# A change to a kernel

A Trainium2 kernel in raw Bass. Each change is traced through the code before it is run; then its result is given, and at the end why.

## The inputs

From the reference program:

~~~python
D_MODEL = 1024
BATCH = 1
SEQ = 512
DEPTH = 2
N_EVEN = (DEPTH + 1) // 2
N_ODD = DEPTH // 2
HEAD_DIM = 64
D_CONV_A = D_MODEL // 2
N_FOX_HEADS = (D_MODEL // 2) // HEAD_DIM
D_FOX = N_FOX_HEADS * HEAD_DIM
SHORT_CONV_WIDTH = 3
CONFORMER_CONV_WIDTH = 31
BLOCK_Q = 128
_FF_RAW = -(-8 * D_MODEL // 3)
D_FF = -(-_FF_RAW // 256) * 256
RMS_EPS = 1e-6
LN_EPS = 1e-5
OFF_GB = 0
OFF_GC = OFF_GB + D_CONV_A
OFF_XA = OFF_GC + D_CONV_A
OFF_Q = OFF_XA + D_CONV_A
OFF_K = OFF_Q + D_FOX
OFF_V = OFF_K + D_FOX
OFF_F = OFF_V + D_FOX
D_IN_EVEN = OFF_F + N_FOX_HEADS
N_A_LAYERS = DEPTH // 2
N_B_LAYERS = DEPTH - N_A_LAYERS
HG_EXPAND = 128
HG_HEADS = D_MODEL // HG_EXPAND
HG_DV = D_MODEL // HG_HEADS
HG_CHUNK = 32
ATT_HEAD_DIM = 64
ATT_Q_HEADS = D_MODEL // ATT_HEAD_DIM
ATT_KV_HEADS = 2
ATT_GROUP = ATT_Q_HEADS // ATT_KV_HEADS
WINDOW = 128
D_FF_2 = 2816
CONV_WIDTH = 3
EPS = 1e-6
F32 = jnp.float32
_drawn_inputs = setup_inputs
def setup_inputs(seed=0):
    out = dict(first_inputs(seed))
    for name, value in second_inputs(seed + 1).items():
        if name != "x":
            out[name + "_2"] = value
    return out
def setup_inputs(seed=0):
    import zlib
    import numpy as np
    out = dict(_drawn_inputs(seed))
    spreads = {}
    factors = {'b_pw1': 4.04,
     'ln_b': 4.315,
     'hg_norm_2': 6.962,
     'hg_lb_logits_2': 8.0,
     'hg_out_norm_2': 8.0,
     'kv_norm_2': 8.0,
     'attn_norm_2': 8.0,
     'attn_sinks_2': 8.0,
     'ffn_norm_2': 5.213,
     'ffn_conv_b_2': 8.0,
     'final_norm_2': 2.837}
    for name, (base, spread) in spreads.items():
        noise = np.random.default_rng([zlib.crc32(name.encode()), seed]).standard_normal(out[name].shape)
        drawn = base * np.exp(spread * noise) if base else spread * noise
        out[name] = __import__('jax').numpy.asarray(drawn.astype(out[name].dtype))
    for name, factor in factors.items():
        out[name] = (out[name] * factor).astype(out[name].dtype)
    return out
~~~

## The kernel

This version passes the check below. Parts that the changes do not touch are left out, as marked.

~~~python
from contextlib import ExitStack
import concourse.bass as bass
from concourse import mybir
F32 = mybir.dt.float32
F32R = mybir.dt.float32r
U32 = mybir.dt.uint32
ALU = mybir.AluOpType
ACT = mybir.ActivationFunctionType
AX_X = mybir.AxisListType.X
P = 128
T = 512
D = 1024
KC = D // P
TT = T // P
FF = 2816
FC = FF // P
FOX_HEADS, FOX_DIM = 8, 64
HG_HEADS = 8
SWA_HEADS, SWA_DIM, WINDOW = 16, 64, 128
SHORT_TAPS, LONG_TAPS, FFN_TAPS = 3, 31, 3
RMS_EPS, LN_EPS = 1e-6, 1e-5
LOW_ROW = 32
NEVER = -1e30
LEVELS = (1, 2, 4, 8, 16, 32, 64)
# ... lines 25 to 39 stand in the diff
    ("c_fq", 16), ("c_i", 8), ("c_g", 8), ("c_out", 8), ("c_ffn_in", 2 * FC), ("c_ffn_out", FC),
    ("d_kv", 2), ("d_q", 8), ("d_out", 8), ("d_ffn_in", 2 * FC), ("d_ffn_out", FC),
)
def starts(parts):
    at, out = 0, {}
    for name, n in parts:
        out[name] = at
        at += n
    return out, at
SLOT, N_SLOTS = starts(SLOT_PARTS)
VEC_PARTS = (
    ("mix_pre", 16), ("mix_post", 16), ("ffn_pre", 16), ("ffn_post", 16),
    ("w_forget", KC * FOX_HEADS), ("b_forget", 1), ("short_conv", SHORT_TAPS * 4),
    ("b_pw1", 16), ("w_dw", LONG_TAPS * KC), ("b_dw", KC), ("ln_g", KC), ("ln_b", KC), ("b_pw2", KC),
    ("hg_norm", KC), ("lb_logits", 2 * KC), ("hg_out_norm", 1), ("kv_norm", KC), ("attn_norm", KC),
    ("sinks", SWA_HEADS), ("ffn_norm_2", 2 * KC), ("ffn_conv_w", 2 * FFN_TAPS * FC), ("ffn_conv_b", 2 * FC),
    ("final_norm", KC),
)
VEC, N_VEC = starts(VEC_PARTS)
STATS = ("a_pre", "a_post", "a_fpre", "a_fpost", "b_pre", "b_post", "b_fpre", "b_fpost",
         "c_pre", "c_fpre", "d_pre", "d_fpre", "final")
DIRECT = ("b_var", "c_head")
ORDER = STATS[:5] + ("b_var",) + STATS[5:9] + ("c_head",) + STATS[9:]
SQ, _ = starts([(s, KC) for s in ORDER])
LATE = ("a_post", "a_fpost", "b_post", "b_fpost", "final")
ACC, _ = starts([(s, KC - 2 if s in LATE else KC - 1) for s in STATS])
POST, _ = starts([(s, DVE_NORMS) for s in LATE[:4]])
SUM, _ = starts([(s, 1) for s in STATS])
USED, _ = starts([(s, KC) for s in DIRECT])
RS, _ = starts([(s, HG_HEADS if s == "c_head" else 1) for s in ORDER])
SPLITS = ("a_pre", "a_gate", "a_fpre", "b_pre", "b_ln", "b_fpre", "c_pre", "c_out", "c_fpre", "d_kv", "d_q", "d_fpre")
SPLIT, _ = starts([(s, 4 if s == "a_gate" else KC) for s in SPLITS])
VALUE, _ = starts([("a_gate", 4), ("b_ln", KC), ("c_out", KC)])
TOK, _ = starts([(s, 1) for s in ("a_pre", "c_pre")])
RESID, _ = starts([(s, KC) for s in ("a_mix", "a_ffn", "b_mix", "b_ffn", "c_mix", "c_ffn", "d_mix", "d_ffn")])
NORMED, _ = starts([(s, KC - DVE_NORMS) for s in ("a_mix", "a_ffn", "b_mix", "b_ffn")])
MADE, _ = starts([(s, KC) for s in ("a_mix", "a_ffn", "b_mix", "b_ffn")])
# ... lines 77 to 106 stand in the diff
            return where.enter_context(nc.sbuf_tensor(name, shape, dt))
        def sem(name):
            return ctx.enter_context(nc.semaphore(name))
        h = sb("h", [P, KC, T], F32)
        with ExitStack() as one:
            m = sb("m", [P, KC, T], F32, one)
        u_hi = sb("u_hi", [P, KC, T], F32R)
        u_lo = sb("u_lo", [P, KC, T], F32R)
        with ExitStack() as landing:
            raw = sb("raw", [P, RING, D], F32, landing)
        w_lo = sb("w_lo", [P, RING, D], F32R)
        w_hi = sb("w_hi", [P, RING, D], F32R)
        sq = sb("sq", [P, 2, T], F32)
        ut = sb("ut", [P, 2, T], F32)
        acc = sb("acc", [P, T], F32)
# ... lines 122 to 124 left out
        ident = identity[:, :]
        ones = sb("ones", [P, P], F32)
# ... lines 127 to 130 left out
        with ExitStack() as fox:
# ... lines 132 to 140 left out
            with ExitStack() as early:
# ... lines 142 to 147 left out
            ident_r = sb("ident_r", [P, P], F32R, fox)
            select = sb("select", [P, FOX_HEADS, P], F32R, fox)
# ... lines 150 to 169 stand in the diff
                cq = sb("cq", [P, HG_HEADS, T], F32, qk)
                ck = sb("ck", [P, HG_HEADS, T], F32, qk)
# ... lines 172 to 174 left out
            cv = sb("cv", [P, TT, D], F32, hgrn)
# ... lines 176 to 186 left out
            ds_ = sb("ds", [P, 2, TT, 2, 2 * WINDOW], F32, swa)
# ... lines 188 to 191 left out
        with ExitStack() as ffn:
# ... lines 193 to 195 left out
        bank = [ctx.enter_context(nc.psum_tensor(f"bank{i}", [P, T], F32)) for i in range(8)]
        STAT, TOK_STAT = bank[4], bank[5]
        raw_landed = [sem(f"raw_landed{j}") for j in range(RING)]
        hi_ready, w_ready, slot_done = sem("hi_ready"), sem("w_ready"), sem("slot_done")
        x_landed = [sem(f"x_landed{c}") for c in range(KC)]
# ... lines 201 to 208 stand in the diff
        made_ready, normed_0, normed, h_ready = (sem(n) for n in ("made_ready", "normed_0", "normed", "h_ready"))
        out_full = sem("out_full")
        gate_ready, ht_ready, hh_ready, hid_ready = sem("gate_ready"), sem("ht_ready"), sem("hh_ready"), sem("hid_ready")
        gconv0_ready, gconv_ready = sem("gconv0_ready"), sem("gconv_ready")
        scaled_out, y_ready, yp_ready, y_stored = (sem(n) for n in ("scaled_out", "y_ready", "yp_ready", "y_stored"))
        a_evac, f_full, f_read, f_exp, f_ln, logf, c_ready = (sem(n) for n in (
            "a_evac", "f_full", "f_read", "f_exp", "f_ln", "logf", "c_ready"))
        gc_evac, gc_ready, z_ready, sconv = sem("gc_evac"), sem("gc_ready"), sem("z_ready"), sem("sconv")
        qk_evac, qkh_ready, qkl_ready, f_evac, c_high, c_low, zeroed, rounded = (sem(n) for n in ("qk_evac", "qkh_ready", "qkl_ready", "f_evac", "c_high", "c_low", "zeroed", "rounded"))
        tok_full, tok_ln, tok_ready = sem("tok_full"), sem("tok_ln"), sem("tok_ready")
        scores_ready, max_ready, exp_ready, inv_ready, p_ready = (sem(n) for n in (
# ... lines 220 to 227 stand in the diff
            "level_full", "level_kept", "upd", "pv_part", "far_full", "far_kept", "co_full", "co_evac", "cg_mul"))
        d_kv_evac, d_vt_full, d_kv_ready, dk_low, d_q_evac, dq_high, dq_low = (sem(n) for n in (
            "d_kv_evac", "d_vt_full", "d_kv_ready", "dk_low", "d_q_evac", "dq_high", "dq_low"))
        ds_full, ds_ready, ds_max, ds_m, ds_nm, ds_exp, ds_sink, ds_den, ds_p = (sem(n) for n in (
            "ds_full", "ds_ready", "ds_max", "ds_m", "ds_nm", "ds_exp", "ds_sink", "ds_den", "ds_p"))
        dpt_full, dpt_ready, do_ready, doh_ready, dol_ready = (sem(n) for n in (
            "dpt_full", "dpt_ready", "do_ready", "doh_ready", "dol_ready"))
        def col(name, i=0, n=1):
            return vec[:, VEC[name] + i:VEC[name] + i + n]
        def window_bank(n, e):
            return bank[4 + 2 * e + n // 2][:, 2 * WINDOW * (n % 2):2 * WINDOW * (n % 2 + 1)]
        def rows_of(e):
            return slice(64 * e, 64 * e + 64)
        def window_small(c):
            at = 32 * (c % 2)
            return tuple(small[:, at + 8 * i:at + 8 * i + 8] for i in range(4))
        def pre_gain(split, c):
            name, at = {"a_pre": ("mix_pre", 0), "b_pre": ("mix_pre", KC), "c_pre": ("hg_norm", 0), "d_kv": ("kv_norm", 0),
                        "d_q": ("attn_norm", 0), "a_fpre": ("ffn_pre", 0), "b_fpre": ("ffn_pre", KC),
                        "c_fpre": ("ffn_norm_2", 0), "d_fpre": ("ffn_norm_2", KC)}[split]
            return col(name, at + c)
# ... lines 249 to 255 stand in the diff
        def ffn_full(eng, l, n):
            half, c = n // 4, n % 4
            if c < 3:
                eng.wait_ge(out_full, FULL[l] + 3 * half + c + 1)
            else:
                eng.wait_ge(slot_done, SLOT[f"{l}_ffn_out"] + HALF * (half + 1))
# ... lines 262 to 264 left out
        def _(sp):
            def load(s, j, n):
                sp.dma_start(raw[:, j, :], weights[n]).then_inc(raw_landed[j], 16)
            def load_x(c):
                sp.dma_start(h[:, c, :], x_t[:, c, :]).then_inc(x_landed[c], 16)
            sp.dma_start(vec[:, 0:KC], vectors[:, 0:KC]).then_inc(gain_landed, 16)
            load(0, 0, 0)
            load_x(0)
            load(1, 1, 1)
            for c in range(1, KC):
                load_x(c)
            load(2, 2, 2)
            sp.dma_start(vec[:, KC:], vectors[:, KC:]).then_inc(vec_landed, 16)
            load(3, 3, 3)
# ... lines 279 to 292 stand in the diff
                else:
                    sp.wait_ge(y_ready, DVE_LAST.index(c) + 1)
                sp.dma_start(out_t[:, c, :], m[:, c, :]).then_inc(y_stored, 16)
            sp.wait_ge(y_stored, 16 * KC)
        @block.gpsimd
        def _(pool):
            def low_part(s, j):
                pool.wait_ge(hi_ready, s + 1)
                pool.tensor_tensor(w_lo[:, j, :], raw[:, j, :], w_hi[:, j, :].bitcast(F32), ALU.subtract)\
                    .then_inc(w_ready, 1)
            def low_parts(a, b):
                if b - a >= RING:
                    with pool.Fori(0, (b - a) // RING) as i:
                        for n in range(RING):
                            low_part(RING * i + a + n, (a + n) % RING)
                for s in range(b - (b - a) % RING, b):
                    low_part(s, s % RING)
            def norm_output(stat):
                pool.wait_ge(rs_ready, RS[stat] + 1)
# ... lines 312 to 352 stand in the diff
            norm_output("b_fpost")
            low_parts(SLOT["c_fq"] + AHEAD - 1, N_SLOTS)
# ... lines 355 to 359 left out
        def _(pe):
            def product(out, wh, wl, xh, xl, start, stop):
                pe.matmul(out, wh, xh, start=start, stop=False)
                pe.matmul(out, wh, xl, start=False, stop=False)
                return pe.matmul(out, wl, xh, start=False, stop=stop)
            def weight(part, j, k, n=P):
                return part[:, j, k * n:(k + 1) * n]
            def chunk(s, i, out, xh, xl, ready=None, ks=range(KC)):
                j = s % RING
                pe.wait_ge(w_ready, s + RING * i + 1)
                for k in ks:
                    if ready:
                        ready(k)
                    last = product(out, weight(w_hi, j, k), weight(w_lo, j, k), xh[:, k, :], xl[:, k, :],
                                   k == 0, k == KC - 1)
                if ks[-1] == KC - 1:
                    last.then_inc(slot_done, 1)
            def two_chunks(s, outs, xh, xl, ready, ready_hi=None):
                pe.wait_ge(w_ready, s + 2)
                for k in range(KC):
# ... lines 380 to 389 left out
                    for e in range(2):
                        j = (s + e) % RING
                        last = product(outs[e][:, :], weight(w_hi, j, k), weight(w_lo, j, k), xh[:, k, :], xl[:, k, :],
# ... lines 393 to 395 left out
            def token_major(s, banks, first, final, free=None):
                j = s % RING
                pe.wait_ge(w_ready, s + 1)
                for t in range(TT):
                    if free:
                        free(t)
                    for k in range(2):
                        xs = slice(t * P, (t + 1) * P)
                        kk = 2 * first + k
                        last = product(banks[t][:, :], u_hi[:, kk, xs], u_lo[:, kk, xs],
# ... lines 406 to 408 left out
            def mean_square(name):
                if name in LATE:
                    pe.wait_ge(acc_ready, ACC[name] + KC - 2)
                    pe.matmul(STAT[:, :], ones[:, :], acc[:, :], start=True, stop=False)
                    pe.wait_ge(sq_ready, SQ[name] + KC)
                    pe.matmul(STAT[:, :], ones[:, :], sq[:, (KC - 1) % 2, :], start=False, stop=True).then_inc(sum_full, 1)
                else:
                    pe.wait_ge(acc_ready, ACC[name] + KC - 1)
                    pe.matmul(STAT[:, :], ones[:, :], acc[:, :], start=True, stop=True).then_inc(sum_full, 1)
                if name in TOK:
                    for t in range(TT):
                        last = pe.matmul(TOK_STAT[:, t:t + 1], acc[:, t * P:(t + 1) * P], ones[:, 0:1], start=True, stop=True)
                    last.then_inc(tok_full, 1)
# ... lines 422 to 521 left out
            def attend(hd, between):
                r = slice(64 * (hd % 2), 64 * (hd % 2) + 64)
                pe.wait_ge(p_ready, 4 * hd + 4)
                for kt in range(TT):
                    for qb in range(kt, TT):
                        last = pe.transpose(bank[4 + kt][:, qb * P:(qb + 1) * P], ap[:, qb, kt * P:(kt + 1) * P], ident)
# ... lines 528 to 531 left out
                for kt in range(TT):
                    pe.wait_ge(pt_ready, 4 * hd + kt + 1)
                    last = pe.matmul(bank[3][r, kt * P:T], av[:, kt, hd * FOX_DIM:(hd + 1) * FOX_DIM],
# ... lines 535 to 565 left out
            post_norm("a_post", SLOT["a_ffn_in"])
# ... lines 567 to 600 stand in the diff
            post_norm("b_fpost", SLOT["c_fq"])
            two_chunks(SLOT["c_fq"], bank[0:2], u_hi, u_lo, normed_input("c_pre"), high_input("c_pre"))
            for n in range(2, 16):
                if n >= 4:
                    pe.wait_ge(c_evac, n - 3)
                chunk(SLOT["c_fq"] + n, 0, bank[n % 4][:, :], u_hi, u_lo)
                if n == 2:
                    mean_square("c_pre")
# ... lines 609 to 634 left out
            for g in range(2):
                for lv in range(N_LEVEL):
# ... lines 637 to 639 left out
                    for e in range(4):
# ... lines 641 to 648 left out
                        for t in range(TT):
# ... lines 650 to 655 left out
                            last = pe.matmul(out, ck[:, hd, s], queries, start=True, stop=True)
# ... lines 657 to 788 left out
        def _(act):
            def log_table(n):
                act.activation(spare[:, n:n + 1], ones[:, 0:1], ACT.Ln)
# ... lines 792 to 799 left out
            def square(name, c, src, bias=0.0):
                if c >= 2:
                    if name in DIRECT:
                        act.wait_ge(sq_used, USED[name] + c - 1)
                    else:
                        act.wait_ge(acc_ready, ACC[name] + max(c - 2, 1))
                act.activation(sq[:, c % 2, :], src, ACT.Square, bias=bias).then_inc(sq_ready, 1)
            def root(name, i=0, src=STAT, scale=1.0 / D, e=0, to=rs):
                n = RS[name] + i
                if name in SUM:
                    act.wait_ge(sum_full, SUM[name] + 1)
                act.activation(to[:, :], src[:, :], ACT.Ln, bias=eps[:, e:e + 1], scale=scale).then_inc(rs_ln, 1)
                if name in TOK:
                    act.wait_ge(tok_full, TOK[name] + 1)
                    act.activation(rs_tok[:, :], TOK_STAT[:, 0:TT], ACT.Ln, bias=eps[:, e:e + 1], scale=scale).then_inc(tok_ln, 1)
                act.wait_ge(rs_ln, n + 1)
                act.activation(to[:, :], to[:, :], ACT.Exp, scale=-0.5).then_inc(rs_ready, 1)
                if name in TOK:
                    act.wait_ge(tok_ln, TOK[name] + 1)
                    act.activation(rs_tok[:, :], rs_tok[:, :], ACT.Exp, scale=-0.5).then_inc(tok_ready, 1)
# ... lines 820 to 923 left out
            for hd in range(FOX_HEADS):
# ... lines 925 to 937 left out
                for kt in range(TT):
                    act.wait_ge(pt_full, 4 * hd + kt + 1)
                    after(act, o_ready, hd)
                    act.activation(apt[:, kt, kt * P:T], bank[4 + kt][:, kt * P:T], ACT.Copy).then_inc(pt_ready, 1)
                conv_over(slots[-1])
                if hd % 2:
                    act.wait_ge(o_ready, hd + 1)
                    act.activation(acat_hi[:, 4 + hd // 2, :], bank[3][:, :], ACT.Copy).then_inc(oh_ready, 1)
            log_table(6)
# ... lines 947 to 949 left out
            feed_forward("a", None)
# ... lines 951 to 1011 stand in the diff
                act.wait_ge(u_ready, n - 1)
                for dst, done in ((by_hi[:, c, :], uh_ready), (ut[:, v % 2, :], ut_ready)):
                    act.activation(dst, by[:, c, :], ACT.Silu, bias=col("ln_b", c), scale=col("ln_g", c)).then_inc(done, 1)
            log_table(7)
            square_out("b_out", "b_post", lambda n: col("b_pw2", n))
# ... lines 1017 to 1026 left out
            for n in range(16):
# ... lines 1028 to 1031 left out
                if n % 2:
                    act.activation(cq[:, c, :], ut[:, c % 2, :], ACT.Sigmoid).then_inc(c_sig, 1)
# ... lines 1034 to 1049 left out
            def head_norm(hd):
                src = bank[2 + hd % 2] if hd < 4 else bank[hd]
# ... lines 1052 to 1159 left out
        def _(dve):
# ... lines 1161 to 1315 left out
            for hd in range(FOX_HEADS):
# ... lines 1317 to 1328 left out
                for n in range(hd * 12 // 8, (hd + 1) * 12 // 8):
# ... lines 1330 to 1336 left out
                    if kind == 1:
# ... lines 1338 to 1342 left out
                        for i, tap in enumerate((2, 1, 0)):
                            w = col("short_conv", tap * 4 + c)
                            if i == 0:
                                ins = dve.tensor_scalar(ay[:, :], az[:, tap:tap + T], w, None, ALU.mult)
                            else:
                                dve.wait_ge(sconv, 4 * c + i)
                                ins = dve.scalar_tensor_tensor(out=ay[:, :], in0=az[:, tap:tap + T], scalar=w,
                                                               in1=ay[:, :], op0=ALU.mult, op1=ALU.add)
                            ins.then_inc(sconv, 1)
# ... lines 1352 to 1357 left out
                if hd % 2:
                    c = 4 + hd // 2
                    dve.wait_ge(oh_ready, hd // 2 + 1)
                    dve.tensor_tensor(acat_lo[:, c, :], bank[3][:, :], acat_hi[:, c, :].bitcast(F32), ALU.subtract)\
                       .then_inc(ol_ready, 1)
            keep_out("a_out", "a_post")
            norm_add("a_mix", "mix_post", 0, "a_fpre", "a_fpre")
            feed_forward("a", None)
# ... lines 1366 to 1412 stand in the diff
            norm_add("b_mix", "mix_post", KC, "b_fpre", "b_fpre")
            feed_forward("b", None)
            keep_ffn("b", "b_fpost")
            norm_add("b_ffn", "ffn_post", KC, "c_pre", "c_pre")
            l0, l1, e0, e1 = col("lb_logits", 0, KC), col("lb_logits", KC, KC), small[:, 16:24], small[:, 24:32]
# ... lines 1418 to 1420 left out
            dve.tensor_tensor(e0, l0, top, ALU.subtract).then_inc(lb_step, 1)
            dve.tensor_tensor(e1, l1, top, ALU.subtract).then_inc(lb_step, 1)
            dve.wait_ge(lb_step, 4)
            dve.tensor_tensor(top, e0, e1, ALU.add).then_inc(lb_step, 1)
# ... lines 1425 to 1429 left out
            dve.tensor_scalar(rest, lb, -1.0, 1.0, ALU.mult, ALU.add).then_inc(lb_step, 1)
# ... lines 1431 to 1634 left out
    before = 0 if lv <= 1 else 4 + 12 * (lv - 2)
    return per_group * g + before + (e + 1 if lv == 1 else 3 * e + 2)
def kernel(**inputs):
# ... lines 1638 to 1663 left out
    weights = np.concatenate(slots)
# ... lines 1665 to 1670 left out
    vectors = np.concatenate([
        columns(a["norm_mix_pre"]), columns(a["norm_mix_post"]), columns(a["norm_ffn_pre"]), columns(a["norm_ffn_post"]),
        forget, b_forget, columns(a["w_short_conv"][0]), columns(a["b_pw1"]), columns(a["w_dw"][0]), columns(a["b_dw"]),
        columns(a["ln_g"]), columns(a["ln_b"]), columns(a["b_pw2"]), columns(a["hg_norm_2"]), columns(a["hg_lb_logits_2"]),
        columns(a["hg_out_norm_2"]), columns(a["kv_norm_2"]), columns(a["attn_norm_2"]),
        np.broadcast_to(a["attn_sinks_2"], (P, SWA_HEADS)), columns(a["ffn_norm_2"]), columns(a["ffn_conv_w_2"]),
# ... lines 1677 to 1680 left out
    squares = np.concatenate([np.eye(P), np.where(colm <= row, 0.0, NEVER),
                              np.where((far >= 0) & (far < WINDOW), far, -NEVER)], 1).astype(np.float32)
# ... lines 1683 to 1693 left out
    for name, v in arrays.items():
        arrays[name] = v = np.ascontiguousarray(v)
        args.append(nc.dram_tensor(f"{name}_dram", v.shape, mybir.dt.from_np(v.dtype), kind="ExternalInput").ap())
    args.append(nc.dram_tensor("out_dram", (P, KC, T), F32, kind="ExternalOutput").ap())
# ... lines 1698 to 1701 left out
~~~

## The check

Each version is built for the chip and then run in the instruction-level simulator with its race detector on. The run must end, and the outputs must be finite and agree with the reference within bounds. A version can fail by a data race, a semaphore race, a deadlock, NaN or inf, wrong values, a read of memory that it has not written, or a refusal by the build. The simulator fills memory that was never written with NaN and refuses most reads of bytes that still belong to an earlier tile. The race detector takes semaphore waits and drains, with what follows from them, as order. Queue order serves between TensorE's matmuls and transposes, except in the row-tile case below; on another engine it does not order a compute instruction's write after an earlier compute instruction's read, whatever the distance. It also counts as data races, when nothing orders them, two engines on one PSUM bank and 32-partition quadrant, reads included; two matmuls from different row tiles of one tiling mode into one bank and quadrant; and two Pool instructions in which different Q7 cores both read or both write the same 16 partitions, the cores being counted from each operand's start partition. A wait on an engine's compute instruction covers its earlier compute instructions. Most reads of SBUF or PSUM bytes last written under another tensor's name are refused, padding included.

## Change 1, to the kernel above

~~~diff
--- before.py
+++ after.py
@@ -25,15 +25,18 @@
 RING = 4
 AHEAD = 3
 HALF = FC // 2
-DVE_CHUNKS, POOL_CHUNK, PE_CHUNKS = (0, 2, 3, 4, 5), 1, (6, 7)
-SHARED, SHARED_FROM = 5, 23
-PROD_SLOT = 6
-PROD_TAPS = 2 * (2 * KC - PROD_SLOT)
+SHIFTS = 4
+GROUPS = P // 32
+STEPS = (LONG_TAPS + SHIFTS - 1) // SHIFTS
+REACH = T + SHIFTS * (STEPS - 1)
+PADDED = REACH + SHIFTS
+CONV_RING = 3
+CONV_LAG = 2
+LANDED = 16 * GROUPS * SHIFTS
 DVE_LAST, POOL_LAST = (0, 1, 3, 4, 6), (2, 5, 7)
 FIRST_TAPS = 3
 DVE_SLOTS = 2
 DVE_NORMS = 2
-CONV_ORDER = (0, 2, 3, 4, 6, 1, 7, 5)
 SLOT_PARTS = (
     ("a_q", 4), ("a_k", 4), ("a_v", 4), ("a_conv", 12), ("a_out", 8), ("a_ffn_in", 2 * FC), ("a_ffn_out", FC),
     ("b_in", 16), ("b_out", 8), ("b_ffn_in", 2 * FC), ("b_ffn_out", FC),
@@ -77,30 +80,13 @@
 FULL, _ = starts([(s, 6) for s in "abcd"])
 HID, _ = starts([(s, FC) for s in "abcd"])
 CONVG, _ = starts([(s, 2 * FC) for s in "cd"])
-def tap_order():
-    items, done, made = [], {}, 0
-    left = {c: 0 for c in DVE_CHUNKS}
-    def taps(n):
-        for _ in range(n):
-            live = [c for c in DVE_CHUNKS if c < made and left[c] < (SHARED_FROM if c == SHARED else LONG_TAPS)][:2]
-            if live:
-                c = min(live, key=lambda c: done.get((c, left[c] - 1), 0))
-                items.append(("tap", c, left[c]))
-                done[c, left[c]] = len(done) + 1
-                left[c] += 1
-    for n in range(2 * KC):
-        per_slot = 0 if n < FIRST_TAPS else 6 + n % 2
-        items.append(("slot", n))
-        taps(min(per_slot, 2))
-        if n % 2:
-            items.append(("gated", n // 2))
-            made += 1
-        taps(per_slot - 2)
-    taps(KC * LONG_TAPS)
-    for c in PE_CHUNKS:
-        last, n = (("slot", 2 * c + 2), 2) if c < KC - 1 else (("gated", c), 12)
-        items.insert(items.index(last) + n, ("low", c))
-    return items, done
+def conformer_order():
+    items = []
+    for c in range(KC):
+        items += [("slot", 2 * c), ("slot", 2 * c + 1), ("gated", c)]
+        if c >= CONV_LAG:
+            items.append(("conv", c - CONV_LAG))
+    return items + [("conv", c) for c in range(KC - CONV_LAG, KC)]
 def build(nc, weights, vectors, squares, select_d, masks_d, x_t, out_t):
     with ExitStack() as ctx:
         def sb(name, shape, dt, where=ctx):
@@ -150,20 +136,19 @@
             acat_hi = sb("acat_hi", [P, KC, T], F32R, fox)
             acat_lo = sb("acat_lo", [P, KC, T], F32R, fox)
         with ExitStack() as conf:
-            bz = sb("bz", [P, KC, T + LONG_TAPS - 1], F32, conf)
-            ba = sb("ba", [P, 2, 2, T], F32, conf)
-            bz_hi = sb("bz_hi", [P, len(PE_CHUNKS), T + LONG_TAPS - 1], F32R, conf)
-            bz_lo = sb("bz_lo", [P, len(PE_CHUNKS), T + LONG_TAPS - 1], F32R, conf)
-            dg_hi = sb("dg_hi", [P, 4, P], F32R, conf)
-            dg_lo = sb("dg_lo", [P, 4, P], F32R, conf)
-            wt_hi = sb("wt_hi", [P, LONG_TAPS * KC], F32R, conf)
-            wt_lo = sb("wt_lo", [P, LONG_TAPS * KC], F32, conf)
             by = sb("by", [P, KC, T], F32, conf)
-            bprod = sb("bprod", [P, 2, T], F32, conf)
-            bown = sb("bown", [P, T], F32, conf)
-            bpart = sb("bpart", [P, T], F32, conf)
+            bshift = sb("bshift", [P, T], F32, conf)
+            bsum = sb("bsum", [P, T], F32, conf)
             bmean = sb("bmean", [P, T], F32, conf)
+            bvar = sb("bvar", [P, T], F32, conf)
             by_hi = sb("by_hi", [P, KC, T], F32R, conf)
+            with ExitStack() as gated:
+                bz = sb("bz", [P, CONV_RING, PADDED], F32, gated)
+                bz4 = sb("bz4", [P, CONV_RING, GROUPS, REACH], F32, gated)
+                bw = sb("bw", [P, CONV_RING, GROUPS * STEPS, 32], F32, gated)
+                bwv = sb("bwv", [P, GROUPS * STEPS, KC], F32, gated)
+                eye = sb("eye", [P, 32], F32, gated)
+                ba = sb("ba", [P, 2, 2, T], F32, gated)
             by_lo = sb("by_lo", [P, KC, T], F32R, conf)
         with ExitStack() as hgrn:
             with ExitStack() as qk:
@@ -201,8 +186,7 @@
         gain_landed, vec_landed, consts_landed, mask_landed, dist_landed = (sem(n) for n in (
             "gain_landed", "vec_landed", "consts_landed", "mask_landed", "dist_landed"))
         acc_ready, sum_full, scaled_ready, t2_ready = sem("acc_ready"), sem("sum_full"), sem("scaled_ready"), sem("t2_ready")
-        wf_ready, wt_ready, zh_ready, zl_ready, dg_ready, dg_used, tap_full, tap_evac = (sem(n) for n in (
-            "wf_ready", "wt_ready", "zh_ready", "zl_ready", "dg_ready", "dg_used", "tap_full", "tap_evac"))
+        wf_ready = sem("wf_ready")
         consts_made = sem("consts_made")
         sq_ready, sq_used, rs_ln, rs_ready = sem("sq_ready"), sem("sq_used"), sem("rs_ln"), sem("rs_ready")
         ut_ready, uh_ready, u_ready = sem("ut_ready"), sem("uh_ready"), sem("u_ready")
@@ -220,8 +204,12 @@
             "scores_ready", "max_ready", "exp_ready", "inv_ready", "p_ready"))
         pt_full, pt_ready, o_ready, oh_ready, ol_ready = (sem(n) for n in (
             "pt_full", "pt_ready", "o_ready", "oh_ready", "ol_ready"))
-        b_evac, b_sig, bz_ready, taps, pool_taps, pool_prod, prod_ready, shared_taps, mean_full, mean_ready, xc_ready, yn_ready = (sem(n) for n in (
-            "b_evac", "b_sig", "bz_ready", "taps", "pool_taps", "pool_prod", "prod_ready", "shared_taps", "mean_full", "mean_ready", "xc_ready", "yn_ready"))
+        b_evac, b_sig, bz_ready, taps_zeroed, taps_landed, bw_ready, conv_full, conv_made = (sem(n) for n in (
+            "b_evac", "b_sig", "bz_ready", "taps_zeroed", "taps_landed", "bw_ready", "conv_full", "conv_made"))
+        bz4_landed = [sem(f"bz4_landed{j}") for j in range(CONV_RING)]
+        shift_full, shift_ready, b_sums, b_squares, mean_full, mean_ready, msq_ready, var_full, var_ready, xc_ready, yn_ready = (
+            sem(n) for n in ("shift_full", "shift_ready", "b_sums", "b_squares", "mean_full", "mean_ready", "msq_ready",
+                             "var_full", "var_ready", "xc_ready", "yn_ready"))
         lb_step, c_evac, c_sig, c_qkf, i_evac, g_evac, g_ready = (sem(n) for n in (
             "lb_step", "c_evac", "c_sig", "c_qkf", "i_evac", "g_evac", "g_ready"))
         level_full, level_kept, upd, pv_part, far_full, far_kept, co_full, co_evac, cg_mul = (sem(n) for n in (
@@ -249,7 +237,7 @@
         wf = vec[:, VEC["w_forget"]:VEC["w_forget"] + KC * FOX_HEADS].rearrange("p (k n) -> p k n", k=KC)\
             .unsqueeze(2).to_broadcast([P, KC, P // FOX_HEADS, FOX_HEADS])
         select_raw = ap[:, 2:4, :].rearrange("p a (b n) -> p (a b) n", n=P)
-        TAP_ITEMS, TAP_DONE = tap_order()
+        B_ITEMS = conformer_order()
         def after(eng, s, n):
             if not (isinstance(n, int) and n <= 0):
                 eng.wait_ge(s, n)
@@ -279,14 +267,50 @@
             sp.dma_start(identity[:, :], squares[:, 0:P]).then_inc(consts_landed, 16)
             sp.dma_start(ap[:, 0, 0:P], squares[:, P:2 * P]).then_inc(consts_landed, 16)
             sp.dma_start(select_raw, select_d).then_inc(consts_landed, 16)
-            with sp.Fori(1, N_SLOTS // RING) as i:
-                for j in range(RING):
-                    sp.wait_ge(slot_done, RING * (i - 1) + j + 1)
-                    sp.dma_start(raw[:, j, :], weights[bass.ds(RING * i + j, 1)].rearrange("o p n -> p (o n)"))\
-                      .then_inc(raw_landed[j], 16)
+            def loads(a, b):
+                with sp.Fori(a // RING, b // RING) as i:
+                    for j in range(RING):
+                        sp.wait_ge(slot_done, RING * (i - 1) + j + 1)
+                        sp.dma_start(raw[:, j, :], weights[bass.ds(RING * i + j, 1)].rearrange("o p n -> p (o n)"))\
+                          .then_inc(raw_landed[j], 16)
+            def load_next(s):
+                sp.wait_ge(slot_done, s - RING + 1)
+                load(s, s % RING, s)
+            def load_taps():
+                sp.wait_ge(taps_zeroed, 1)
+                for i in range(SHIFTS):
+                    to = slice(32 * i, 32 * i + 32)
+                    sp.dma_start(eye[to, :], squares[0:32, 0:32]).then_inc(taps_landed, 16)
+                    for g in range(GROUPS):
+                        first = VEC["w_dw"] + i * KC
+                        steps = (LONG_TAPS - 1 - i) // SHIFTS + 1
+                        of = vectors[32 * g:32 * g + 32, VEC["w_dw"]:VEC["w_dw"] + LONG_TAPS * KC]\
+                            .rearrange("p (t c) -> p t c", c=KC)[:, i::SHIFTS, :]
+                        sp.dma_start(bwv[to, g * STEPS:g * STEPS + steps, :], of).then_inc(taps_landed, 16)
+            def shift_gated(c):
+                b = c % CONV_RING
+                sp.wait_ge(bz_ready, c + 1)
+                if c >= CONV_RING:
+                    sp.wait_ge(conv_full, GROUPS * (c - CONV_RING + 1))
+                for g in range(GROUPS):
+                    for i in range(SHIFTS):
+                        sp.dma_start(bz4[32 * i:32 * i + 32, b, g, :], bz[32 * g:32 * g + 32, b, i:i + REACH])\
+                          .then_inc(bz4_landed[b], 16)
+            first = SLOT["b_in"]
+            loads(RING, first - first % RING)
+            for s in range(first - first % RING, first + RING):
+                load_next(s)
+            load_taps()
+            for c in range(KC):
+                for s in (first + RING + 2 * c, first + RING + 2 * c + 1):
+                    load_next(s)
+                shift_gated(c)
+            last = first + RING + 2 * KC
+            for s in range(last, last + -last % RING):
+                load_next(s)
+            loads(last + -last % RING, N_SLOTS - N_SLOTS % RING)
             for n in range(N_SLOTS - N_SLOTS % RING, N_SLOTS):
-                sp.wait_ge(slot_done, n - RING + 1)
-                load(n, n % RING, n)
+                load_next(n)
             for c in range(KC):
                 if c in POOL_LAST:
                     sp.wait_ge(yp_ready, POOL_LAST.index(c) + 1)
@@ -312,41 +336,29 @@
                 pool.wait_ge(made_ready, MADE[f"{stat[0]}_{'ffn' if 'f' in stat else 'mix'}"] + KC)
                 for c in range(DVE_NORMS, KC):
                     pool.tensor_tensor(m[:, c, :], m[:, c, :], rs[:, :], ALU.mult).then_inc(normed, 1)
-            def add_product(tap):
-                c = POOL_CHUNK
-                pool.wait_ge(prod_ready, tap + 1)
-                after(pool, pool_taps, tap - 1)
-                pool.tensor_tensor(by[:, c, :], by[:, c, :], bprod[:, tap % 2, :], ALU.add).then_inc(pool_taps, 1)
-            own = []
-            def own_tap(c, tap, to, count, n):
-                w = col("w_dw", tap * KC + c).to_broadcast([P, T])
-                if n == 0:
-                    pool.wait_ge(bz_ready, c + 1)
-                    pool.tensor_tensor(to, bz[:, c, tap:tap + T], w, ALU.mult).then_inc(count, 1)
-                    return
-                pool.wait_ge(count, n)
-                pool.tensor_tensor(bown[:, :], bz[:, c, tap:tap + T], w, ALU.mult).then_inc(pool_prod, 1)
-                own.append(tap)
-                pool.wait_ge(pool_prod, len(own))
-                pool.tensor_tensor(to, to, bown[:, :], ALU.add).then_inc(count, 1)
+            def tap_blocks(c):
+                b = c % CONV_RING
+                if c >= CONV_RING:
+                    pool.wait_ge(conv_full, GROUPS * (c - CONV_RING + 1))
+                rows = bwv[:, :, c:c + 1].to_broadcast([P, GROUPS * STEPS, 32])
+                cols = eye[:, :].unsqueeze(1).to_broadcast([P, GROUPS * STEPS, 32])
+                pool.tensor_tensor(bw[:, b, :, :], rows, cols, ALU.mult).then_inc(bw_ready, 1)
             pool.wait_ge(w_ready, DVE_SLOTS)
             low_parts(DVE_SLOTS, SLOT["a_ffn_in"] + AHEAD - 1)
             norm_output("a_post")
             low_parts(SLOT["a_ffn_in"] + AHEAD - 1, SLOT["b_in"] + AHEAD - 1)
             norm_output("a_fpost")
             low_parts(SLOT["b_in"] + AHEAD - 1, SLOT["b_in"] + AHEAD)
+            pool.memset(bwv[:, :, :], 0.0).then_inc(taps_zeroed, 1)
             for n in range(2 * KC):
                 s = SLOT["b_in"] + AHEAD + n
                 low_part(s, s % RING)
-                if n >= PROD_SLOT:
-                    first = 2 * (n - PROD_SLOT) + 1
-                    add_product(first)
-                    add_product(first + 1)
-            for tap in range(PROD_TAPS + 1, LONG_TAPS):
-                own_tap(POOL_CHUNK, tap, by[:, POOL_CHUNK, :], pool_taps, tap - 1)
-            pool.wait_ge(pool_taps, LONG_TAPS - 1)
-            for n, tap in enumerate(range(SHARED_FROM, LONG_TAPS)):
-                own_tap(SHARED, tap, bpart[:, :], shared_taps, n)
+                if n == 1:
+                    pool.wait_ge(taps_landed, 16 * SHIFTS * (GROUPS + 1))
+                if 1 <= n <= CONV_RING:
+                    tap_blocks(n - 1)
+                if n % 2 and n // 2 >= CONV_RING:
+                    tap_blocks(n // 2)
             low_parts(SLOT["b_out"] + AHEAD, SLOT["b_ffn_in"] + AHEAD - 1)
             norm_output("b_post")
             low_parts(SLOT["b_ffn_in"] + AHEAD - 1, SLOT["c_fq"] + AHEAD - 1)
@@ -567,34 +579,40 @@
             feed_forward("a")
             post_norm("a_fpost", SLOT["b_in"])
             two_chunks(SLOT["b_in"], bank[0:2], u_hi, u_lo, normed_input("b_pre"), high_input("b_pre"))
-            for n in range(2, 16):
-                if n >= 4:
-                    pe.wait_ge(b_evac, n - 3)
-                chunk(SLOT["b_in"] + n, 0, bank[n % 4][:, :], u_hi, u_lo)
-                if n == 2:
-                    mean_square("b_pre")
-            for i, c in enumerate(PE_CHUNKS):
-                pe.wait_ge(zl_ready, i + 1)
-                for tap in range(LONG_TAPS):
-                    n = LONG_TAPS * i + tap
-                    pe.wait_ge(dg_ready, 2 * n + 2)
-                    product(bank[5 + i][:, :], dg_hi[:, n % 4, :], dg_lo[:, n % 4, :], bz_hi[:, i, tap:tap + T],
-                            bz_lo[:, i, tap:tap + T], tap == 0, tap == LONG_TAPS - 1).then_inc(dg_used, 1)
-            for n, c in enumerate(CONV_ORDER):
-                if c in PE_CHUNKS:
-                    pe.wait_ge(tap_evac, PE_CHUNKS.index(c) + 1)
-                elif c == POOL_CHUNK:
-                    pe.wait_ge(pool_taps, LONG_TAPS - 1)
-                elif c == SHARED:
-                    pe.wait_ge(taps, len(TAP_DONE) + 1)
-                else:
-                    pe.wait_ge(taps, TAP_DONE[c, LONG_TAPS - 1])
-                last = pe.matmul(STAT[:, :], ones[:, :], by[:, c, :], start=(n == 0), stop=(n == KC - 1))
-            last.then_inc(mean_full, 1)
-            pe.wait_ge(mean_ready, 1)
-            for c in range(KC):
-                pe.wait_ge(sq_ready, SQ["b_var"] + c + 1)
-                pe.matmul(STAT[:, :], ones[:, :], sq[:, c % 2, :], start=(c == 0), stop=(c == KC - 1)).then_inc(sq_used, 1)
+            def depthwise(c):
+                b = c % CONV_RING
+                out = bank[5 + b]
+                pe.wait_ge(bw_ready, c + 1)
+                pe.wait_ge(bz4_landed[b], LANDED * (c // CONV_RING + 1))
+                if c >= CONV_RING:
+                    pe.wait_ge(conv_made, c - CONV_RING + 1)
+                for q in range(STEPS):
+                    for g in range(GROUPS):
+                        last = pe.matmul(out[32 * g:32 * g + 32, :], bw[:, b, g * STEPS + q, :],
+                                         bz4[:, b, g, SHIFTS * q:SHIFTS * q + T], start=(q == 0), stop=(q == STEPS - 1))
+                        if q == STEPS - 1:
+                            last.then_inc(conv_full, 1)
+            for what, n in B_ITEMS[4:]:
+                if what == "slot":
+                    if n >= 4:
+                        pe.wait_ge(b_evac, n - 3)
+                    chunk(SLOT["b_in"] + n, 0, bank[n % 4][:, :], u_hi, u_lo)
+                    if n == 2:
+                        mean_square("b_pre")
+                    if n == 2 * CONV_LAG + 3:
+                        pe.wait_ge(conv_made, 1)
+                        pe.matmul(STAT[:, :], ones[:, :], by[:, 0, :], start=True, stop=True).then_inc(shift_full, 1)
+                elif what == "conv":
+                    depthwise(n)
+            pe.wait_ge(shift_ready, 1)
+            pe.wait_ge(b_sums, KC - 2)
+            pe.matmul(STAT[:, :], ones[:, :], bsum[:, :], start=True, stop=False)
+            pe.wait_ge(b_squares, KC - 2)
+            pe.matmul(bank[7][:, :], ones[:, :], acc[:, :], start=True, stop=False)
+            pe.wait_ge(conv_made, KC)
+            pe.matmul(STAT[:, :], ones[:, :], by[:, KC - 1, :], start=False, stop=True).then_inc(mean_full, 1)
+            pe.wait_ge(sq_ready, SQ["b_var"] + KC)
+            pe.matmul(bank[7][:, :], ones[:, :], sq[:, (KC - 1) % 2, :], start=False, stop=True).then_inc(var_full, 1)
             out_chunks("b_out", by_hi, by_lo, consumed("b_mix"), normed_input("b_ln"), high_input("b_ln"))
             post_norm("b_post", SLOT["b_ffn_in"])
             feed_forward("b")
@@ -951,61 +969,36 @@
             ffn_square_out("a", "a_fpost")
             scaled_input("b_pre", "a_ffn")
             square_h("b_pre", "a_ffn")
-            act.activation(wt_hi[:, :], col("w_dw", 0, LONG_TAPS * KC), ACT.Copy).then_inc(wt_ready, 1)
-            def high_gated(i):
-                act.wait_ge(bz_ready, PE_CHUNKS[i] + 1)
-                act.activation(bz_hi[:, i, :], bz[:, PE_CHUNKS[i], :], ACT.Copy).then_inc(zh_ready, 1)
-            def diagonal(i, tap):
-                n, at = LONG_TAPS * i + tap, tap * KC + PE_CHUNKS[i]
-                after(act, dg_used, n - 3)
-                act.activation(dg_hi[:, n % 4, :], ident, ACT.Identity, scale=col("w_dw", at)).then_inc(dg_ready, 1)
-                act.activation(dg_lo[:, n % 4, :], ident, ACT.Identity, scale=wt_lo[:, at:at + 1]).then_inc(dg_ready, 1)
             first_slots(SLOT["b_in"], "b_pre")
-            for n in range(16):
-                c = n // 2
-                if n >= 3:
+            def square_made(c):
+                act.wait_ge(xc_ready, c + 1)
+                if c >= 2:
+                    act.wait_ge(b_squares, max(c - 2, 1))
+                act.activation(sq[:, c % 2, :], by[:, c, :], ACT.Square).then_inc(sq_ready, 1)
+            for what, n in B_ITEMS:
+                if what == "slot" and n >= 3:
                     slot_over(SLOT["b_in"] + n)
-                if n % 2:
-                    act.wait_ge(b_evac, n + 1)
-                    act.activation(ba[:, c % 2, 1, :], ba[:, c % 2, 1, :], ACT.Sigmoid, bias=col("b_pw1", KC + c)).then_inc(b_sig, 1)
-                if n >= PROD_SLOT:
-                    for tap in range(0 if n == PROD_SLOT else 2 * (n - PROD_SLOT) + 1, 2 * (n - PROD_SLOT) + 3):
-                        at = tap * KC + POOL_CHUNK
-                        if tap == 0:
-                            act.wait_ge(bz_ready, POOL_CHUNK + 1)
-                            act.activation(by[:, POOL_CHUNK, :], bz[:, POOL_CHUNK, 0:T], ACT.Identity, scale=col("w_dw", at),
-                                           bias=col("b_dw", POOL_CHUNK)).then_inc(prod_ready, 1)
-                        else:
-                            after(act, pool_taps, tap - 2)
-                            act.activation(bprod[:, tap % 2, :], bz[:, POOL_CHUNK, tap:tap + T], ACT.Copy,
-                                           scale=col("w_dw", at)).then_inc(prod_ready, 1)
-                if n % 2 and c in PE_CHUNKS[:-1]:
-                    high_gated(PE_CHUNKS.index(c))
-                if n == 2 * KC - 2:
-                    act.wait_ge(wt_ready, 2)
-                    for tap in range(4):
-                        diagonal(0, tap)
-            def tap_over(i):
-                act.wait_ge(dg_used, LONG_TAPS * (i + 1))
-                act.activation(by[:, PE_CHUNKS[i], :], bank[5 + i][:, :], ACT.Identity, bias=col("b_dw", PE_CHUNKS[i]))\
-                   .then_inc(tap_evac, 1)
-            for i, c in enumerate(PE_CHUNKS):
-                for tap in range(0 if i else 4, LONG_TAPS):
-                    if tap == 6 and i == 0:
-                        high_gated(PE_CHUNKS.index(KC - 1))
-                    elif tap == 6:
-                        tap_over(i - 1)
-                    diagonal(i, tap)
-                if i == len(PE_CHUNKS) - 1:
-                    tap_over(i)
-            log_table(5)
+                    c = n // 2 - CONV_LAG - 1
+                    if n % 2 == 0 and c >= 1:
+                        square_made(c - 1)
+                elif what == "gated":
+                    act.wait_ge(b_evac, 2 * n + 2)
+                    act.activation(ba[:, n % 2, 1, :], ba[:, n % 2, 1, :], ACT.Sigmoid, bias=col("b_pw1", KC + n)).then_inc(b_sig, 1)
+                elif what == "conv" and n == 0:
+                    act.wait_ge(conv_full, GROUPS)
+                    act.activation(by[:, 0, :], bank[5][:, :], ACT.Identity, bias=col("b_dw", 0)).then_inc(conv_made, 1)
+                elif what == "conv" and n == 1:
+                    act.wait_ge(shift_full, 1)
+                    act.activation(bshift[:, :], STAT[:, :], ACT.Copy, scale=1.0 / P).then_inc(shift_ready, 1)
+            act.preload_act_table_set("natural_log_exp_and_others")
+            for c in range(KC - CONV_LAG - 2, KC):
+                square_made(c)
             act.wait_ge(mean_full, 1)
+            act.activation(bshift[:, :], STAT[:, :], ACT.Square, scale=1.0 / D).then_inc(msq_ready, 1)
             act.activation(bmean[:, :], STAT[:, :], ACT.Copy, scale=1.0 / D).then_inc(mean_ready, 1)
-            for c in range(KC):
-                act.wait_ge(xc_ready, c + 1)
-                square("b_var", c, by[:, c, :])
-            act.wait_ge(sq_used, USED["b_var"] + KC)
-            root("b_var", e=1)
+            act.wait_ge(var_ready, 1)
+            root("b_var", src=bvar, scale=1.0, e=1)
+            act.preload_act_table_set("silu_and_others")
             for c in range(KC):
                 n, v = SPLIT["b_ln"] + c, VALUE["b_ln"] + c
                 act.wait_ge(yn_ready, c + 1)
@@ -1366,47 +1359,66 @@
             keep_ffn("a", "a_fpost")
             norm_add("a_ffn", "ffn_post", 0, "b_pre", "b_pre")
             dve.memset(bz[:, :, 0:LONG_TAPS - 1], 0.0)
-            dve.wait_ge(wt_ready, 1)
-            dve.tensor_tensor(wt_lo[:, :], col("w_dw", 0, LONG_TAPS * KC), wt_hi[:, :].bitcast(F32), ALU.subtract)\
-               .then_inc(wt_ready, 1)
+            dve.memset(bz[:, :, LONG_TAPS - 1 + T:], 0.0)
             dve.wait_ge(rs_ready, RS["b_pre"] + 1)
-            for item in TAP_ITEMS:
-                c = item[1]
-                if item[0] == "slot":
-                    n = item[1]
+            def sums(c):
+                if c > 1:
+                    dve.wait_ge(b_sums, c - 1)
+                first = by[:, 0, :] if c == 1 else bsum[:, :]
+                dve.tensor_tensor(bsum[:, :], first, by[:, c, :], ALU.add).then_inc(b_sums, 1)
+            def squares_of(c):
+                dve.wait_ge(sq_ready, SQ["b_var"] + c + 1)
+                if c > 1:
+                    dve.wait_ge(b_squares, c - 1)
+                dve.tensor_tensor(acc[:, :], sq[:, 0, :] if c == 1 else acc[:, :], sq[:, c % 2, :], ALU.add).then_inc(b_squares, 1)
+            def shifted(c):
+                if c == 0:
+                    dve.wait_ge(shift_ready, 1)
+                    dve.tensor_tensor(by[:, 0, :], by[:, 0, :], bshift[:, :], ALU.subtract).then_inc(xc_ready, 1)
+                    return
+                dve.wait_ge(conv_full, GROUPS * (c + 1))
+                dve.scalar_tensor_tensor(out=by[:, c, :], in0=bank[5 + c % CONV_RING][:, :], scalar=col("b_dw", c),
+                                         in1=bshift[:, :], op0=ALU.add, op1=ALU.subtract).then_inc(xc_ready, 1)
+            for what, n in B_ITEMS:
+                if what == "slot":
                     dve.wait_ge(slot_done, SLOT["b_in"] + n + 1)
                     after(dve, bz_ready, n // 2 - 1)
                     dve.tensor_tensor(ba[:, n // 2 % 2, n % 2, :], bank[n % 4][:, :], rs[:, :], ALU.mult).then_inc(b_evac, 1)
-                elif item[0] == "gated":
-                    dve.wait_ge(b_evac, 2 * c + 1)
-                    dve.wait_ge(b_sig, c + 1)
-                    dve.scalar_tensor_tensor(out=bz[:, c, LONG_TAPS - 1:], in0=ba[:, c % 2, 0, :], scalar=col("b_pw1", c),
-                                             in1=ba[:, c % 2, 1, :], op0=ALU.add, op1=ALU.mult).then_inc(bz_ready, 1)
-                elif item[0] == "low":
-                    i = PE_CHUNKS.index(c)
-                    dve.wait_ge(zh_ready, i + 1)
-                    dve.tensor_tensor(bz_lo[:, i, :], bz[:, c, :], bz_hi[:, i, :].bitcast(F32), ALU.subtract).then_inc(zl_ready, 1)
-                else:
-                    tap = item[2]
-                    w = col("w_dw", tap * KC + c)
-                    if tap == 0:
-                        dve.wait_ge(bz_ready, c + 1)
-                        ins = dve.tensor_scalar(by[:, c, :], bz[:, c, 0:T], w, col("b_dw", c), ALU.mult, ALU.add)
-                    else:
-                        dve.wait_ge(taps, TAP_DONE[c, tap - 1])
-                        ins = dve.scalar_tensor_tensor(out=by[:, c, :], in0=bz[:, c, tap:tap + T], scalar=w, in1=by[:, c, :],
-                                                       op0=ALU.mult, op1=ALU.add)
-                    ins.then_inc(taps, 1)
-            dve.wait_ge(taps, len(TAP_DONE))
-            dve.wait_ge(shared_taps, LONG_TAPS - SHARED_FROM)
-            dve.tensor_tensor(by[:, SHARED, :], by[:, SHARED, :], bpart[:, :], ALU.add).then_inc(taps, 1)
+                elif what == "gated":
+                    if n >= CONV_RING:
+                        dve.wait_ge(bz4_landed[n % CONV_RING], LANDED * (n // CONV_RING))
+                    dve.wait_ge(b_evac, 2 * n + 1)
+                    dve.wait_ge(b_sig, n + 1)
+                    dve.scalar_tensor_tensor(out=bz[:, n % CONV_RING, LONG_TAPS - 1:LONG_TAPS - 1 + T], in0=ba[:, n % 2, 0, :],
+                                             scalar=col("b_pw1", n), in1=ba[:, n % 2, 1, :], op0=ALU.add, op1=ALU.mult)\
+                       .then_inc(bz_ready, 1)
+                elif n >= 1:
+                    if n == 1:
+                        shifted(0)
+                    shifted(n)
+                    dve.wait_ge(xc_ready, n)
+                    if n >= 2:
+                        sums(n - 1)
+                    if n >= 3:
+                        squares_of(n - 2)
+            squares_of(KC - 2)
+            dve.wait_ge(msq_ready, 1)
+            dve.wait_ge(var_full, 1)
+            dve.scalar_tensor_tensor(out=bvar[:, :], in0=bank[7][:, :], scalar=1.0 / D, in1=bshift[:, :],
+                                     op0=ALU.mult, op1=ALU.subtract).then_inc(var_ready, 1)
             dve.wait_ge(mean_ready, 1)
-            for c in range(KC):
+            def centred(c):
+                dve.wait_ge(xc_ready, c + 1)
                 dve.tensor_tensor(by[:, c, :], by[:, c, :], bmean[:, :], ALU.subtract).then_inc(xc_ready, 1)
+            centred(0)
+            centred(1)
             dve.wait_ge(rs_ready, RS["b_var"] + 1)
             for c in range(KC + 2):
                 if c < KC:
+                    dve.wait_ge(xc_ready, KC + c + 1)
                     dve.tensor_tensor(by[:, c, :], by[:, c, :], rs[:, :], ALU.mult).then_inc(yn_ready, 1)
+                if c + 2 < KC:
+                    centred(c + 2)
                 if c >= 2:
                     low_of("b_ln", c - 2, by_lo[:, c - 2, :], by_hi[:, c - 2, :])
             keep_out("b_out", "b_post", lambda n: col("b_pw2", n))
~~~

### Trace

1. The diff, hunk by hunk.
- Constants: `SHIFTS = 4`, `GROUPS = 4`, `STEPS = 34 // 4 = 8`, `REACH = 512 + 28 = 540`, `PADDED = 544`, `CONV_RING = 3`, `CONV_LAG = 2`, `LANDED = 256`.
- `conformer_order` replaces `tap_order`.
- Buffers: `bshift`, `bsum`, `bvar`, and a nested stack with `bz`, `bz4`, `bw`, `bwv`, `eye`, `ba`; `by_lo` comes after that stack.
- Semaphores: the tap and diagonal ones go; `taps_zeroed`, `taps_landed`, `bw_ready`, `conv_full`, `conv_made`, `bz4_landed[3]`, `shift_*`, `b_sums`, `b_squares`, `msq_ready`, `var_*` come.
- SP: the load loop is split; `load_taps` and `shift_gated` are added.
- Pool: memset of `bwv`, then `tap_blocks`.
- PE: `depthwise` into banks 5 to 7, the shift sum in bank 4, variance sums in bank 7.
- ACT: `square_made`, evacuation of chunk 0, the shift, mean and variance root.
- DVE: padding memsets, `sums`, `squares_of`, `shifted`, `centred`.

2. Item order. `B_ITEMS` begins slot 0, slot 1, gated 0, slot 2, slot 3, gated 1, slot 4, slot 5, gated 2, conv 0, slot 6, slot 7, gated 3, conv 1. It ends slot 14, slot 15, gated 7, conv 5, conv 6, conv 7. PE takes `B_ITEMS[4:]`, so it begins at slot 3. Does slot 2 get lost? Index 0 is slot 0, 1 slot 1, 2 gated 0, 3 slot 2, 4 slot 3. `two_chunks` covers only slots 0 and 1, so PE appears to skip slot 2, along with `if n == 2: mean_square("b_pre")`.

3. That count is worth repeating, since it decides a wait. `items += [("slot", 2 * c), ("slot", 2 * c + 1), ("gated", c)]` for c = 0 gives indices 0, 1, 2; for c = 1 the pair is slot 2 at index 3 and slot 3 at index 4. The slice `[4:]` therefore starts with `("slot", 3)`. No printed line outside the loop issues `chunk(SLOT["b_in"] + 2, ...)`: the line before it is `two_chunks(SLOT["b_in"], bank[0:2], ...)`, and the old loop ran `range(2, 16)`.

4. What follows on PE. `mean_square("b_pre")` is never called, so `sum_full` is not incremented for b_pre. The ACT `root` opens with `act.wait_ge(sum_full, SUM[name] + 1)`. DVE stands at `dve.wait_ge(rs_ready, RS["b_pre"] + 1)` before its items. Slot 3's `chunk` waits for `w_ready` only, and then increments `slot_done` one short. PE next reaches slot 4 with `pe.wait_ge(b_evac, 1)`. `b_evac` comes from DVE after the `rs_ready` wait. ACT's b_pre root, which lies in left-out helper lines, was fed by the removed-from-reach `mean_square`. The printed lines give no other increment of `sum_full` for b_pre, so DVE, ACT and PE all stand still. One caveat is that the root call itself is unseen.

5. Tap weights. `bwv[32i + r, 8g + q, c]` takes tap `4q + i` of channel `32g + r`. For i = 0, 1, 2 `steps` is 8; for i = 3 it is 27 // 4 + 1 = 7. The missing tap 31 stays zero from the memset, which SP awaits by `taps_zeroed`. DMAs: 4 × (1 + 4) = 20, giving 320, and Pool waits for `16 * SHIFTS * (GROUPS + 1)` = 320. The full count is awaited, as the Trainium skill's page on DMA asks.

6. Convolution indices. The DMA reads `bz[..., i:i + 540]`, at most 543 of 544. The matmul reads `4q : 4q + 512`, at most 540. Columns 542 and 543 are zeroed by the second memset. The four groups of one bank have different output quadrants and one row tile, from partition 0; `start=(q == 0)` clears only its own quadrant, as the Trainium skill's PSUM page describes. Values would be right.

7. Bank reuse: who increments `conv_made`? PE waits in three places: `pe.wait_ge(conv_made, c - CONV_RING + 1)` for c = 3 to 7, `pe.wait_ge(conv_made, 1)` at slot 7, and `pe.wait_ge(conv_made, KC)` before the last mean matmul. The increments: ACT's conv 0, `bias=col("b_dw", 0)).then_inc(conv_made, 1)`. DVE's `shifted(c)` for c ≥ 1 evacuates bank `5 + c % 3`, but ends in `.then_inc(xc_ready, 1)`. ACT's conv 1 increments `shift_ready`. The semaphore is newly declared here, so unchanged left-out lines cannot hold it. Its maximum is 1.

8. Trips. `depthwise(3)` wants 1, met. `depthwise(4)` wants 2, never met. PE stops there, after slot 13 and gated 6. DVE then waits at conv 4 for `conv_full` 20, while SP's `shift_gated(7)` and Pool's `tap_blocks(7)` want `conv_full` 20 too. Even past that, `conv_made` 8 could not come. This second stop is independent of steps 2 to 4.

9. Anything earlier of another kind? `bz` slot 0 is rewritten at gated 3 after `bz4_landed[0]` 256, so the DMA reads are over. The next DMAs to that semaphore follow `bz_ready`, which DVE raises after its wait, and `conv_full` 4; no increment overlaps a wait. `bw` slot 0 is rewritten after `conv_full` 4. `by[:, 0]` is subtracted in place only after `shift_ready`, which follows the PE read. `sq` slot 0 at c = 2 awaits `b_squares` 1.

10. Space. `by_lo` lies over the `gated` buffers (6528 + 25920 + 12288 + 1024 + 128 + 8192 = 54080 bytes); it is written after the last convolutions were awaited through the variance chain. The whole conformer stack is smaller than before. The Pool product reads and writes SBUF only, from partition 0. `act.preload_act_table_set` is a builder call about which the Trainium skill does not say.

11. Weighing. Two stops stand on every schedule: PE omits slot 2 and `mean_square("b_pre")`, and `conv_made` never exceeds 1 while `depthwise(4)` needs 2. No race was found ahead of either, and no refusal is shown. The forecast is a run that does not end.

Verdict before the run: it deadlocks (chance of passing: 3 in 100).

### Result

The version deadlocked.

~~~text
DeadlockException: Deadlock detected!
simulate(): machine quiescent with 22 timeline(s) still parked — deadlock:
  core 0 I-11442: parked on SemWait { wait: SyncWait { sync_type: semaphore, id: 129, ant_name: Some("rs_ready"), wait_mode: sem_ge_imm, wait_value: Some(5), wait_reg: None }, receive_overhead_ns: 11 }
  core 0 I-158: parked on SemWait { wait: SyncWait { sync_type: semaphore, id: 182, ant_name: Some("bz_ready"), wait_mode: sem_ge_imm, wait_value: Some(1), wait_reg: None }, receive_overhead_ns: 0 }
  core 0 I-2765: parked on SemWait { wait: SyncWait { sync_type: semaphore, id: 180, ant_name: Some("b_evac"), wait_mode: sem_ge_imm, wait_value: Some(1), wait_reg: None }, receive_overhead_ns: 12 }
  core 0 I-488: parked on SemWait { wait: SyncWait { sync_type: semaphore, id: 104, ant_name: Some("hi_ready"), wait_mode: sem_ge_imm, wait_value: Some(105), wait_reg: None }, receive_overhead_ns: 35 }
[cut]
~~~

## Trying a fix

Steps 2 to 4 explain DVE's `rs_ready` 5 (`RS["b_pre"] + 1`), SP's `bz_ready` 1 and PE's `b_evac` 1; the list is cut. Steps 7 and 8 find `conv_made` short. Likewise `sq_used` lost b_var's eight increments, while `USED["c_head"]` still counts them. All counts need mending.

~~~diff
--- before.py
+++ after.py
@@ -62,5 +62,5 @@
 STATS = ("a_pre", "a_post", "a_fpre", "a_fpost", "b_pre", "b_post", "b_fpre", "b_fpost",
          "c_pre", "c_fpre", "d_pre", "d_fpre", "final")
-DIRECT = ("b_var", "c_head")
+DIRECT = ("c_head",)
 ORDER = STATS[:5] + ("b_var",) + STATS[5:9] + ("c_head",) + STATS[9:]
 SQ, _ = starts([(s, KC) for s in ORDER])
@@ -586,5 +586,5 @@
                 pe.wait_ge(bz4_landed[b], LANDED * (c // CONV_RING + 1))
                 if c >= CONV_RING:
-                    pe.wait_ge(conv_made, c - CONV_RING + 1)
+                    pe.wait_ge(xc_ready, c - CONV_RING + 1)
                 for q in range(STEPS):
                     for g in range(GROUPS):
@@ -593,5 +593,5 @@
                         if q == STEPS - 1:
                             last.then_inc(conv_full, 1)
-            for what, n in B_ITEMS[4:]:
+            for what, n in B_ITEMS[3:]:
                 if what == "slot":
                     if n >= 4:
@@ -610,5 +610,5 @@
             pe.wait_ge(b_squares, KC - 2)
             pe.matmul(bank[7][:, :], ones[:, :], acc[:, :], start=True, stop=False)
-            pe.wait_ge(conv_made, KC)
+            pe.wait_ge(xc_ready, KC)
             pe.matmul(STAT[:, :], ones[:, :], by[:, KC - 1, :], start=False, stop=True).then_inc(mean_full, 1)
             pe.wait_ge(sq_ready, SQ["b_var"] + KC)
~~~

PE now issues slot 2 and the `b_pre` sum. `xc_ready` reaches c + 1 after DVE's `shifted(c)`, so it frees each bank and reaches 8 before the last mean matmul; its first count also follows ACT's evacuation through `shift_ready`. `USED["c_head"]` becomes 0, matching a counter that the variance no longer raises. The remaining risk is an unseen use of that counter or table, or an ordering fault that the deadlock hid. A pass is likelier than not. Chance of passing: 77 in 100.

The patched version passed the check.

The run confirms the four edits together; no hunk was tested alone, and the patched version was not run on a chip. The patch cures the fault and keeps the whole change. For `depthwise(3)` alone, `xc_ready` 1 asks for DVE's `shifted(0)` as well as ACT's evacuation, where `conv_made` 1 would serve; that overlap is given up. The `DIRECT` edit rests on c_head calls in left-out lines.

## Why change 1 failed

The rule is from the code: `wait_ge` passes only if enough increments are issued. Before the change, `for n in range(2, 16)` took up exactly where `two_chunks` stopped and so also reached `mean_square("b_pre")`. The slice `B_ITEMS[4:]` starts one slot later, at slot 3, so neither slot 2 nor that sum is issued.

The same rule governs the two counts behind it. The evacuation of banks 5 and 6 was counted by `tap_evac`, one increment for each of the two chunks in `PE_CHUNKS`, and the eight b_var matmuls each ended in `.then_inc(sq_used, 1)`, which is what `USED["c_head"]` of 8 stood for. Left at 8, it would likely make a third hang, not run.

A chip would hang too, not run: the Trainium skill's page on hangs names unsatisfiable semaphore waits as a cause.

The trace in hindsight. The forecast was right, by the right cause. Steps 2 and 3 decided it, and step 4 followed it to the waits in the message. Recounted: 20 tap DMAs give 320; the gated buffers total 54080 bytes; `depthwise(4)` needs `conv_made` 2 against a maximum of 1.

Step 4 rested on the left-out root call, and said so; `rs_ready` 5 settles that doubt. The second fault of steps 7 and 8 was hidden behind the first and never reached by a run; in the patched version `xc_ready` serves the waits in `depthwise` and before the last mean matmul, while the wait at slot 7 keeps `conv_made` 1, which ACT's one increment meets. The trace missed that `sq_used` lost its b_var increments while `USED["c_head"]` still counted eight of them.

To carry over. When a loop over a generated item list replaces a numbered loop, write out the first items and check that the slice starts at the first one not yet issued. For each new or thinned semaphore, total the increments against the largest wait, offsets from tables such as `USED` included.
